# A change to a kernel

A Trainium2 kernel in raw Bass. Each change is traced through the code before it is run; then its result is given, and at the end why.

## The inputs

From the reference program:

~~~python
D_MODEL = 1024
BATCH = 1
SEQ = 256
DEPTH = 2
GRID_W = 64
CTX_LEN = 256
HEAD_DIM = 64
EPS = 1e-6
NEG = -1e30
FOURIER_WIDTH = D_MODEL // 2
FOURIER_GROUPS = 4
FOURIER_GROUP_CH = FOURIER_WIDTH // FOURIER_GROUPS
WIN_Q_HEADS = (D_MODEL // 2) // HEAD_DIM
WIN_KV_HEADS = 2
WIN_RADIUS = 128
WIN_BLOCK = 128
EV_IN_WIDTH = FOURIER_WIDTH + (WIN_Q_HEADS + 2 * WIN_KV_HEADS) * HEAD_DIM
EV_OUT_WIDTH = FOURIER_WIDTH + WIN_Q_HEADS * HEAD_DIM
NA_HEADS = D_MODEL // HEAD_DIM
NA_KH = 8
NA_KW = 16
ROPE_THETA = 10000.0
ROPE_FREQS = HEAD_DIM // 4
D_FF = ((8 * D_MODEL // 3 + 255) // 256) * 256
N_EVEN = (DEPTH + 1) // 2
N_ODD = DEPTH // 2
DEPTH_2 = 1
N_META = 16
D_HY = 512
HY_GROUPS = 8
HY_SHORT = 3
HY_EMB = 33
HY_BANDS = (HY_EMB - 1) // 2
HY_FFN = 64
HY_TARGET = 1e-2
HY_DECAY_HI = 0.3
HY_DECAY_LO = 1.5
D_RG = 1024
RG_HEADS = 8
RG_HEAD_DIM = D_RG // RG_HEADS
RG_CONV = 4
RG_C = 8.0
PEER_HEADS = 8
N_KEYS = 128
N_EXPERTS = N_KEYS * N_KEYS
D_KEY = 256
def setup_inputs(seed=0):
    out = dict(first_inputs(seed))
    for name, value in second_inputs(seed + 1).items():
        if name != "x":
            out[name + "_2"] = value
    return out
def setup_inputs(seed=0):
    import zlib
    import numpy as np
    out = dict(_drawn_inputs(seed))
    spreads = {}
    factors = {'norm1_g': 5.924,
     'norm2_g': 3.662,
     'ev_q_norm': 8.0,
     'ev_k_norm': 8.0,
     'ev_sink': 8.0,
     'od_q_norm': 8.0,
     'od_k_norm': 8.0,
     'od_rel_bias': 8.0,
     'g_final_2': 24.985,
     'b_gate_2': 54.832,
     'hy_freq_2': 37.477,
     'rg_gate_b_2': 200.0,
     'g_ffn_2': 200.0,
     'meta_2': 8.0,
     'g_mix_2': 8.0,
     'hy_conv_b_2': 8.0,
     'hy_w1_2': 2.699,
     'hy_b1_2': 2.699,
     'hy_w2_2': 2.814,
     'hy_b2_2': 3.702,
     'hy_w3_2': 2.704,
     'hy_b3_2': 3.581,
     'rg_conv_b_2': 64.0,
     'rg_gate_w_2': 18.192,
     'rg_lambda_2': 60.672}
    for name, (base, spread) in spreads.items():
        noise = np.random.default_rng([zlib.crc32(name.encode()), seed]).standard_normal(out[name].shape)
        drawn = base * np.exp(spread * noise) if base else spread * noise
        out[name] = __import__('jax').numpy.asarray(drawn.astype(out[name].dtype))
    for name, factor in factors.items():
        out[name] = (out[name] * factor).astype(out[name].dtype)
    return out
~~~

## The kernel

This version passes the check below. Parts that the changes do not touch are left out, as marked.

~~~python
from contextlib import ExitStack
import numpy as np
import concourse.bass as bass
from concourse import mybir
F32 = mybir.dt.float32
F32R = mybir.dt.float32r
U32 = mybir.dt.uint32
ALU = mybir.AluOpType
ACT = mybir.ActivationFunctionType
AX = mybir.AxisListType.X
P = 128
D = 1024
DC = D // P
L = 256
C = 256
T = L + C
QT = L // P
FF = 2816
FC = FF // P
# ... lines 20 to 23 left out
LT = META + L
# ... lines 25 to 31 left out
KEYS = 128
PH = 8
TOPK = 16
RING = 6
PARTS = 3
# ... lines 37 to 39 left out
STREAM = [("ada0a", 16), ("ev_in", 10), ("ada0b", 32), ("ada1a", 16), ("ev_out", 8), ("ffn_gu0", 2 * FC), ("ffn_d0", FC),
          ("od_in", 24), ("ada1b", 32), ("od_out", 8), ("ffn_gu1", 2 * FC), ("ffn_d1", FC),
          ("w_in2a", 16), ("rg_gate0", 2), ("w_in2b", 12), ("rg_gate1", 2), ("w_in2c", 16), ("rg_out", 8),
          ("hy_out", 4), ("w_out2", 8), ("wq", 16), ("peer", 2 * KEYS)]
SLOT = {}
_at = 0
for _n, _c in STREAM:
# ... lines 47 to 52 stand in the diff
TILE = {}
_at = 0
for _n, _c in TILES:
    TILE[_n] = _at
    _at += _c
# ... lines 58 to 62 left out
for _n, _c in PARAMS:
# ... lines 64 to 67 left out
H0 = 4096
P0 = 8192
SQ0 = 20480
R0 = 26624
# ... lines 72 to 74 left out
COS0 = 40960
SIN0 = 41472
MASKO0 = 41984
SMALL0 = 42496
# ... lines 79 to 111 left out
TAIL0 = 32768
# ... lines 113 to 115 left out
for _n, _c in SMALLS:
# ... lines 117 to 126 left out
NSMALL = SP0 + 96 - SMALL0
ATT = [dict(pairs=4, qt=4), dict(pairs=8, qt=2)]
UNITS = 32
# ... lines 130 to 142 stand in the diff
        bank = [ctx.enter_context(nc.psum_tensor(f"bank{i}", [P, 512], F32)) for i in range(8)]
        def sem(name):
            return ctx.enter_context(nc.semaphore(name))
        def view(at, *dims, parts=P):
            n = int(np.prod(dims))
            if at >= SMALL0:
                v = small_zone[0:parts, at - SMALL0:at - SMALL0 + n]
            elif at >= TAIL0:
                assert at + n <= SMALL0
                v = tail_zone[0:parts, at - TAIL0:at - TAIL0 + n]
            else:
                assert at + n <= TAIL0
                v = main_zone[0:parts, at:at + n]
            if len(dims) == 2:
                return v.rearrange("p (a b) -> p a b", a=dims[0])
            if len(dims) == 3:
                return v.rearrange("p (a b c) -> p a b c", a=dims[0], b=dims[1])
            if len(dims) == 4:
                return v.rearrange("p (a b c d) -> p a b c d", a=dims[0], b=dims[1], c=dims[2])
            return v
        def small(name):
            return view(SMALL0 + SM[name], dict(SMALLS)[name])
        def par(name, i, parts=P):
            return view(PAR0 + PAR[name] + i, 1, parts=parts)
        ident, ones, block64, perm, iota = (small(n) for n in ("ident", "ones", "block", "perm", "iota"))
        landed = [sem(f"weights_landed{r}") for r in range(RING)]
        blocks_used = sem("weight_blocks_used")
        params_in = sem("params_in")
        x_in = sem("x_in")
        even_in = sem("even_tables_in")
        bias_in = sem("bias_in")
        hyena_in = sem("hyena_tables_in")
        meta_in = sem("meta_tokens_in")
# ... lines 176 to 184 left out
        scaled_ready = sem("scaled_ready")
        normed = sem("normed")
        x_ready = sem("x_ready")
        tile_ready = sem("tile_ready")
        tile_free = sem("tile_free")
# ... lines 190 to 198 left out
        qk_normed = sem("qk_normed")
        rot_ready = sem("rotated_ready")
        rot_read = sem("rotated_read")
        cos_ready = sem("cos_part_ready")
# ... lines 203 to 210 left out
        rsum_ready = sem("rsum_reciprocal_ready")
        probs_ready = sem("probs_ready")
# ... lines 213 to 215 left out
        o_copied = sem("attention_out_copied")
# ... lines 217 to 252 left out
        oh1 = sem("first_one_hot_ready")
        oh2 = sem("second_one_hot_ready")
# ... lines 255 to 260 stand in the diff
        parts_begun = sem("expert_blocks_begun")
        w_hi = sem("weight_high_parts")
        w_lo = sem("weight_low_parts")
# ... lines 264 to 274 left out
        out_done = sem("out_done")
        X = view(X0, DC, T)
# ... lines 277 to 284 stand in the diff
        silu_c = view(CS_0, DC, 2)
        PR = view(PR0, 44, LT)
        norms = [
            dict(src=X, n=T, out=H, sq=view(SQ0, DC, T), layer=0, which=0),
            dict(src=X, n=T, out=H, sq=view(SQ0, DC, T), layer=0, which=1),
            dict(src=X, n=T, out=H, sq=view(SQ0, DC, T), layer=1, which=0),
            dict(src=X[:, :, 0:L], n=L, out=H[:, :, 0:L], sq=view(SQ0, DC, L), layer=1, which=1),
# ... lines 292 to 294 left out
        def halves(n):
            return [(0, L, 0), (L, T, 1)][:n // L]
        projections = [view(P0, 10, T), view(P0, 24, T)]
# ... lines 298 to 300 left out
        att_e = view(SQ0 + 1040, 2, 520)
        att_pt = view(SQ0 + 2080, 2, 4, P)
        mask_e = view(MASKE0, 4, T)
        bias = view(BIAS0, QT, 16, L)
        mask_o = view(MASKO0, QT, L)
        stat = view(ST0, 4, 2 * UNITS)
# ... lines 307 to 318 left out
        def evacuated(eng, name, count):
            eng.wait_ge(tile_free, TILE[name] + count)
# ... lines 321 to 353 stand in the diff
            sp.wait_ge(out_done, 16 * QT)
        @block.tensor
        def _(pe):
            def weights(s, i=None):
                v = 16 * (s // RING + 1)
                pe.wait_ge(landed[s % RING], v if i is None else i * 16 + v)
                return ring[:, (s % RING) * 1024:(s % RING + 1) * 1024].rearrange("p (k m) -> p k m", k=8)
            def bank_of(n, i=None):
                if n >= LB:
                    pe.wait_ge(tile_free, n - LB + 1 if i is None else i * RING + (n - LB + 1))
                return bank[n % LB]
            def project(name, count, rhs, w, start=0, until=None):
                s0, n0 = SLOT[name], TILE[name]
                def tile(j, i=None):
                    wb = weights(s0 + j, i)
                    o = bank_of(n0 + j, i)
                    for k in range(DC):
                        mm = pe.matmul(o[:, 0:w], wb[:, k, :], rhs[:, k, :], start=(k == 0), stop=(k == DC - 1))
                        if k == 0:
                            mm.then_inc(blocks_used, 1)
                    mm.then_inc(tile_ready, 1)
                if start or until:
                    for j in range(start, until or count):
                        tile(j)
                    return
                rounds = count // RING
                if rounds >= 2:
                    with pe.Fori(0, rounds) as i:
                        for j in range(RING):
                            tile(j, i)
                    rest = range(rounds * RING, count)
                else:
                    rest = range(count)
                for j in rest:
                    tile(j)
            def packed(name, tiles, chunks, rhs, w):
                for m in range(tiles):
                    o = bank_of(TILE[name] + m)
                    for k in range(chunks):
                        b = m * chunks + k
                        if b % 8 == 0:
                            wb = weights(SLOT[name] + b // 8)
                        mm = pe.matmul(o[:, 0:w], wb[:, b % 8, :], rhs(m, k), start=(k == 0), stop=(k == chunks - 1))
                        if b % 8 == 0:
                            mm.then_inc(blocks_used, 1)
                    mm.then_inc(tile_ready, 1)
            def ada(name, j, col, signal=False):
                wb = weights(SLOT[name] + j)
# ... lines 402 to 463 left out
            def v_turn(l):
                pr = projections[l]
                c0, n, done = [(9, 1, 0), (16, 8, 1)][l]
# ... lines 467 to 473 left out
            def attention(l):
# ... lines 475 to 489 left out
                def turn(i):
                    pe.wait_ge(probs_ready, u0 + i + 1)
# ... lines 492 to 497 left out
                def values(i):
                    pair, qt, half = us[i]
                    pe.wait_ge(pt_copied, u0 + i + 1)
                    if i >= 2:
                        pe.wait_ge(o_copied, u0 + i - 1)
# ... lines 503 to 506 left out
                for i in range(UNITS + 3):
                    if i < UNITS:
                        scores(i)
                        n = len(fill[l])
                        for f in fill[l][i * n // UNITS:(i + 1) * n // UNITS]:
                            ada(*f)
                    if 0 <= i - 2 < UNITS:
                        turn(i - 2)
# ... lines 515 to 526 stand in the diff
                ada("ada0a", j, 2 * j, j == 15)
            norm(0)
            pe.wait_ge(normed, 1)
            project("ev_in", 10, H, T)
# ... lines 531 to 539 left out
            pe.wait_ge(normed, 3)
# ... lines 541 to 550 left out
            pe.wait_ge(normed, 5)
# ... lines 552 to 559 left out
            def rg_gates(d):
                pe.wait_ge(xc_ready, d + 1)
                name = f"rg_gate{d}"
                for m in range(16):
                    o = bank_of(TILE[name] + m)
                    if m % 8 == 0:
                        wb = weights(SLOT[name] + m // 8)
# ... lines 567 to 573 left out
            def dft(n):
                kind, f = n // 3, n % 3
                src = [ut, ut, ks[:, 0], ks[:, 1]][kind]
# ... lines 577 to 678 left out
            gate_tokens()
            with pe.Fori(1, L // 16) as i:
# ... lines 681 to 690 stand in the diff
                                       start=(k == 0 and n == 0), stop=(k == DC - 1 and n == 2))
                        if k == 0 and n == 0:
                            mm.then_inc(parts_begun, 1)
# ... lines 694 to 704 stand in the diff
                mm.then_inc(acc_ready if last else ev_used, 1)
            up(0, 0)
# ... lines 707 to 709 left out
            with pe.Fori(1, KEYS // 3) as i:
# ... lines 711 to 718 left out
        def _(act):
            links = [0]
            def link(ins):
                links[0] += 1
                ins.then_inc(act_chain, 1)
                act.wait_ge(act_chain, links[0])
            def norm(k):
# ... lines 726 to 728 left out
                elif k == 4:
                    act.wait_ge(x_ready, 1)
                    act.wait_ge(meta_in, 16)
                else:
                    evacuated(act, ["ev_out", "ffn_d0", "od_out", "", "w_out2"][k - 1], DC)
# ... lines 734 to 740 stand in the diff
                            shift = MOD[:, d["layer"], 24 * d["which"] + c, s:s + 1]
                            last = act.activation(d["out"][:, c, a:b], d["out"][:, c, a:b], ACT.Identity, bias=shift)
                    last.then_inc(normed, 1)
            def tile(name, j):
                act.wait_ge(tile_ready, TILE[name] + j + 1)
                return bank[(TILE[name] + j) % LB]
# ... lines 747 to 754 left out
            def v_copy(l):
                act.wait_ge(qk_ready, l + 1)
                n, done = [(1, 0), (8, 1)][l]
                for j in range(n):
                    act.wait_ge(vt_ready, done + j + 1)
                    act.activation(V[l][:, :, j, :], bank[2 + (done + j) % 2][:, :].rearrange("p (k n) -> p k n", k=4),
                                   ACT.Copy).then_inc(vt_copied, 1)
            def attention(l):
                u0 = l * UNITS
                for i in range(UNITS + 2):
                    if i < UNITS:
                        act.wait_ge(rowmax_ready, u0 + i + 1)
                        if i >= 2:
                            act.wait_ge(pt_ready, u0 + i - 1)
                        act.activation(att_e[:, i % 2, 0:T + 1], att_s[:, i % 2, 0:T + 1], ACT.Exp,
                                       bias=stat[:, 1, u0 + i:u0 + i + 1],
                                       accum_out=stat[:, 2, u0 + i:u0 + i + 1]).then_inc(exp_ready, 1)
                    j = i - 2
                    if 0 <= j < UNITS:
                        act.wait_ge(pt_ready, u0 + j + 1)
                        if j >= 2:
# ... lines 776 to 787 stand in the diff
            for j in range(10):
                b = tile("ev_in", j)
                last = act.activation(projections[0][:, j, :], b[:, :], ACT.Copy)
                last.then_inc(tile_free, 1)
            for u in range(9):
                if u < 8:
# ... lines 794 to 796 left out
                    act.activation(view(SQ0 + 4096 + 512 * (u % 2), 512), bank[4 + u % 2][:, :], ACT.Copy).then_inc(f1_copied, 1)
                if u >= 1:
                    v = u - 1
                    act.wait_ge(f2_ready, v + 1)
                    act.activation(H[:, v // 2, (v % 2) * L:(v % 2 + 1) * L], bank[6 + v % 2][:, 0:L], ACT.Copy).then_inc(f2_copied, 1)
            qk_norm(0)
# ... lines 803 to 809 stand in the diff
                last = act.activation(projections[1][:, j, :], b[:, :], ACT.Copy)
                last.then_inc(tile_free, 1)
            qk_norm(1)
# ... lines 813 to 819 stand in the diff
            ut, uf, kf = view(UT0, 3, HY), view(UF0, 2, 3, HY), view(KF0, 2, 3, HY)
            def split2(a, b):
                for j in range(a, b):
                    name, first = [("w_in2a", 0), ("w_in2b", 16), ("w_in2c", 28)][(j >= 16) + (j >= 28)]
                    p = tile(name, j - first)[:, 0:LT]
# ... lines 825 to 832 left out
                    last.then_inc(tile_free, 1)
            def gate_tiles(d):
                if d == 1:
                    act.wait_ge(scanned, 1)
                for m in range(16):
                    p = tile(f"rg_gate{d}", m)[:, 0:LT]
                    act.activation([RG, IG][m // 8][:, m % 8, :], p, ACT.Sigmoid,
                                   bias=par("rgb", 16 * d + m)).then_inc(tile_free, 1)
# ... lines 841 to 856 left out
            sp = view(SP0, 6, 16)
# ... lines 858 to 878 left out
            for m in range(DC):
                p = tile("rg_out", m)
                act.activation(MG[:, m, :], p[:, 0:L], ACT.Copy).then_inc(tile_free, 1)
            for tt in range(3):
                act.wait_ge(ut_ready, tt + 1)
                act.activation(ut[0:TTW[tt], tt, :], bank[6 + tt % 2][0:TTW[tt], :], ACT.Copy).then_inc(ut_copied, 1)
# ... lines 885 to 888 left out
            act.wait_ge(normed, 6)
            for j in range(16):
                b = tile("wq", j)
                last = act.activation(q[:, j, :], b[:, 0:L], ACT.Copy)
                last.then_inc(tile_free, 1)
            s = view(S0, 8, 512)
            for n in range(8):
                act.wait_ge(ks_ready, n + 1)
                act.activation(s[:, n, :], bank[4 + n % 2][:, :], ACT.Copy).then_inc(ks_copied, 1)
# ... lines 898 to 900 left out
            for n, at in enumerate((E1T0, E2T0, GT0)):
                act.wait_ge(picks_t, n + 1)
                act.activation(view(at, L), bank[4 + n][:, 0:L], ACT.Copy).then_inc(picks_copied, 1)
            gates = view(0, KEYS, L)
            act.wait_ge(n2_split, 1)
            with act.Fori(0, L // 16) as i:
                for g in range(4):
                    act.wait_ge(gate_psum, i * 4 + (g + 1))
                    act.activation(gates[:, :, bass.ds(i * 16 + 4 * g, 4)].rearrange("p e t -> p t e"),
# ... lines 910 to 945 stand in the diff
                act.wait_ge(ysq_ready, n + 1)
            act.wait_ge(yvar_ready, 1)
            act.activation(stat[:, 1, 0:QT], stat[:, 1, 0:QT], ACT.Sqrt).then_inc(ystd_ready, 1)
        @block.vector
        def _(dve):
            links = [0]
            def link(ins):
                links[0] += 1
                ins.then_inc(dve_chain, 1)
                dve.wait_ge(dve_chain, links[0])
# ... lines 956 to 959 left out
            def stt(o, a, s, b, op0, op1):
                return dve.scalar_tensor_tensor(out=o, in0=a, scalar=s, in1=b, op0=op0, op1=op1)
            def tt_(o, a, b, op):
                return dve.tensor_tensor(o, a, b, op)
            def mods(l, which):
                a, b = [(0, 16), (16, 48)][which]
                dve.wait_ge(ada_ready, 2 * l + which + 1)
# ... lines 967 to 972 left out
            def norm(k):
# ... lines 974 to 976 left out
                ts(rstd[:, 0:n], bank[6][:, 0:n], 1.0 / D, EPS, ALU.mult, ALU.add).then_inc(var_ready, 1)
                dve.wait_ge(std_ready, k + 1)
# ... lines 979 to 990 stand in the diff
            def qk_norm(l):
                base = sum(QKN[:l])
                for j, (c, w, off) in enumerate(qk_chunks(l)):
                    dve.wait_ge(qk_sums, base + j + 1)
                    ts(view(R0 + off, w), bank[4 + (base + j) % 2][:, 0:w], 1.0 / HD, EPS, ALU.mult, ALU.add).then_inc(qk_sums_read, 1)
# ... lines 996 to 1004 left out
                last.then_inc(qk_normed, 1)
# ... lines 1006 to 1010 left out
                dve.wait_ge(cos_ready, 1)
                tt_(projections[0][:, 4:9, :], view(R0, 5, T), view(SQ0, 5, T), ALU.add).then_inc(qk_ready, 1)
            def attention(l):
                u0 = l * UNITS
                us = list(units(l))
                if l == 1:
                    dve.wait_ge(exp_ready, UNITS)
                    link(dve.memset(att_s[:, :, T:T + 1], NEG))
                for i in range(UNITS + 3):
                    if i < UNITS:
                        pair, qt, half = us[i]
                        s = att_s[:, i % 2]
                        b = bank[i % 2]
                        dve.wait_ge(scores_ready, u0 + i + 1)
                        if i >= 2:
                            dve.wait_ge(exp_ready, u0 + i - 1)
                        if l == 0:
                            dve.tensor_copy(s[:, T:T + 1], par("sink", pair + 4 * half))
                            last = stt(s[:, 0:T], b[:, 0:T], HD ** -0.5, mask_e[:, qt, :], ALU.mult, ALU.add)
                        else:
                            if i == 0:
                                dve.wait_ge(bias_masked, 1)
                            ts(s[:, L:T], b[:, L:T], HD ** -0.5, None, ALU.mult)
                            last = stt(s[:, 0:L], b[:, 0:L], HD ** -0.5, bias[:, qt, 2 * pair + half, :], ALU.mult, ALU.add)
                        last.then_inc(scores_read, 1)
                        dve.wait_ge(scores_read, u0 + i + 1)
                        u = u0 + i
                        link(dve.tensor_reduce(stat[:, 0, u:u + 1], s[:, 0:T + 1], AX, ALU.max))
                        ts(stat[:, 1, u:u + 1], stat[:, 0, u:u + 1], -1.0, None, ALU.mult).then_inc(rowmax_ready, 1)
                    j = i - 1
                    if 0 <= j < UNITS:
                        dve.wait_ge(exp_ready, u0 + j + 1)
                        dve.reciprocal(stat[:, 3, u0 + j:u0 + j + 1], stat[:, 2, u0 + j:u0 + j + 1]).then_inc(rsum_ready, 1)
                    j = i - 3
                    if 0 <= j < UNITS:
                        pair, qt, half = us[j]
                        h = slice(64 * half, 64 * half + 64)
                        dve.wait_ge(o_ready, u0 + j + 1)
                        dve.tensor_copy(H[h, MIXC[l] + pair, qt * P:(qt + 1) * P], bank[4 + j % 2][h, 0:P]).then_inc(o_copied, 1)
            def residual(name, l, chunk, w):
                for m in range(DC):
                    b = tile(name, m)
# ... lines 1053 to 1064 stand in the diff
            qk_norm(0)
            attention(0)
            mods(0, 1)
# ... lines 1068 to 1083 stand in the diff
            sp = view(SP0, 6, 16)
            lam = view(PAR0 + PAR["rlam"], 16)
            link(ts(sp[:, 0, :], lam, -1.0, None, ALU.mult))
            tt_(sp[:, 0, :], sp[:, 0, :], lam, ALU.min).then_inc(lam_neg, 1)
            dve.wait_ge(lam_exp, 1)
            link(ts(sp[:, 2, :], sp[:, 1, :], 2.0, None, ALU.add))
# ... lines 1090 to 1124 left out
            def rg_scan(d):
                dve.wait_ge(mult_ready, d + 1)
                first = slice(0, 1) if d == 0 else slice(LT - 1, LT)
# ... lines 1128 to 1273 left out
            tt_(GV, GV, GS.unsqueeze(2).broadcast_to([P, NP, TOPK]), ALU.mult).then_inc(picks_ready, 1)
            link(dve.tensor_copy(n2p[:, 0], N2))
            tt_(n2p[:, 1], N2, n2p[:, 0].bitcast(F32), ALU.subtract).then_inc(n2_split, 1)
# ... lines 1277 to 1280 left out
            def rows(i=None):
                def col(v, j, n=1):
                    return v[:, j:j + n] if i is None else v[:, bass.ds(i * 16 + j, n)]
                for g in range(2):
                    if i is not None:
                        dve.wait_ge(gate_psum, i * 4 + (2 * g - 2))
                    tt_(one2[:, 8 * g:8 * g + OWN2, :], col(e2, 8 * g, OWN2).unsqueeze(2).broadcast_to([P, OWN2, P]),
                        iota.unsqueeze(1).broadcast_to([P, OWN2, P]), ALU.is_equal).then_inc(oh2, 1)
# ... lines 1289 to 1291 left out
            with dve.Fori(1, L // 16) as i:
                rows(i)
# ... lines 1294 to 1304 stand in the diff
                g = gates[:, e, :] if i is None else gates[:, bass.ds(i * 3 + e, 1), :].rearrange("p a t -> p (a t)")
                tt_(p, p, g, ALU.mult).then_inc(a_full, 1)
                dve.wait_ge(a_full, e + 1 if i is None else i * 3 + (e + 1))
                if i is not None:
                    dve.wait_ge(ev_used, i * 3 + (e - 2))
                elif e >= 3:
                    dve.wait_ge(ev_used, e - 2)
# ... lines 1312 to 1333 stand in the diff
            dve.wait_ge(ystd_ready, 1)
            link(dve.reciprocal(stat[:, 1, 0:QT], stat[:, 1, 0:QT]))
# ... lines 1336 to 1342 left out
        def _(pool):
            pool.dma_start(view(SMALL0, NSM), t["smalls"][:, :]).then_inc(params_in, 16)
            pool.dma_start(view(PAR0, NPAR), t["params"][:, :]).then_inc(params_in, 16)
            pool.dma_start(X[:, :, 0:L], t["xT"].rearrange("(c p) n -> p c n", p=P)).then_inc(x_in, 16)
            pool.dma_start(X[:, :, L:T], t["ctxT"].rearrange("(c p) n -> p c n", p=P)).then_inc(x_in, 16)
            pool.dma_start(view(DFTE0, 1280), t["dft_even"][:, :]).then_inc(even_in, 16)
# ... lines 1349 to 1354 stand in the diff
                    r0 = 3 - (2 * qt + qr)
                    pool.dma_start(bias[64 * qr:64 * qr + 64, qt, :, :],
                                   t["rel_bias"][:, :, r0 * 64:(r0 + 4) * 64].rearrange("h q k -> q h k")).then_inc(bias_in, 16)
            pool.wait_ge(bias_in, 16 * 5)
            for qt in range(QT):
# ... lines 1360 to 1377 stand in the diff
            pool.dma_start(view(FSIN0, 3 * FQ), t["dft_sin"][:, :]).then_inc(hyena_in, 16)
            pool.dma_start(view(ICOS0, 3 * LT), t["idft_cos"][:, :]).then_inc(hyena_in, 16)
            pool.dma_start(view(ISIN0, 3 * LT), t["idft_sin"][:, :]).then_inc(hyena_in, 16)
            pool.dma_start(view(KF0, 2 * 3 * HY), t["decay"][:, :]).then_inc(hyena_in, 16)
            pool.dma_start(view(FILT0, LT, parts=EMB), t["hyena_z"][:, :]).then_inc(hyena_in, 16)
            pool.dma_start(view(FILT0 + LT, HF, parts=EMB), t["hy_w1"][:, :]).then_inc(hyena_in, 16)
            pool.dma_start(view(FILT0 + LT + HF, HF, parts=HF), t["hy_w2"][:, :]).then_inc(hyena_in, 16)
            pool.dma_start(view(FILT0 + LT + 2 * HF, 2 * HY, parts=HF + 1), t["hy_w3"][:, :]).then_inc(hyena_in, 16)
            pool.wait_ge(hyena_done, 1)
            pool.dma_start(view(KEYT0, 16 * KEYS), t["keysT"][:, :]).then_inc(keys_in, 16)
# ... lines 1388 to 1468 left out
    return dict(smalls=smalls, rope_cos=cos, rope_sin=sin, dft_even=dft_even, mask_even=mask_even,
                mask_odd=np.ascontiguousarray(mask_odd), dft_cos=rows(np.cos(a), FQ), dft_sin=rows(np.sin(a), FQ),
                idft_cos=rows(((np.cos(a) * wf) / N).T, LT), idft_sin=rows(((np.sin(a) * wf) / N).T, LT),
                decay=np.concatenate([rows(dec, HY), rows(decb, HY)], 1), hyena_z=z.T.astype(f))
# ... lines 1473 to 1479 left out
def layout(x):
# ... lines 1481 to 1486 left out
    parts = {
# ... lines 1488 to 1503 left out
    stream = np.empty((NSLOTS, P, 1024), np.float32)
    for name, count in STREAM:
# ... lines 1506 to 1531 left out
    return dict(
        stream=stream, params=params, xT=x["x"][0].T, ctxT=x["ctx"][0].T, metaT=x["meta_2"].T, rel_bias=rb,
# ... lines 1534 to 1552 left out
~~~

## The check

Each version is built for the chip and then run in the instruction-level simulator with its race detector on. The run must end, and the outputs must be finite and agree with the reference within bounds. A version can fail by a data race, a semaphore race, a deadlock, NaN or inf, wrong values, a read of memory that it has not written, or a refusal by the build. The simulator fills memory that was never written with NaN and refuses most reads of bytes that still belong to an earlier tile.

## Change 1, to the kernel above

~~~diff
--- before.py
+++ after.py
@@ -47,6 +47,16 @@
     SLOT[_n] = _at
     _at += _c
 NSLOTS = _at
+SPLIT = ("ffn_gu0", "ffn_d0", "ffn_gu1", "ffn_d1", "peer")
+ORD = {}
+KIND = []
+_n = [0, 0]
+for _name, _c in STREAM:
+    _k = _name in SPLIT
+    ORD[_name] = _n[_k]
+    for _i in range(_c):
+        KIND.append((_k, _n[_k], _name, _i))
+        _n[_k] += 1
 TILES = [("ev_in", 10), ("ev_out", 8), ("ffn_gu0", 2 * FC), ("ffn_d0", 8), ("od_in", 24), ("od_out", 8),
          ("ffn_gu1", 2 * FC), ("ffn_d1", 8), ("w_in2a", 16), ("rg_gate0", 16), ("w_in2b", 12),
          ("rg_gate1", 16), ("w_in2c", 16), ("rg_out", 8), ("hy_out", 8), ("w_out2", 8), ("wq", 16)]
@@ -130,13 +140,22 @@
 def build(nc, t, out):
     with ExitStack() as ctx:
         small_zone = ctx.enter_context(nc.sbuf_tensor("small_zone", [P, NSMALL], F32))
-        main_zone = ctx.enter_context(nc.sbuf_tensor("main_zone", [P, TAIL0], F32))
         ring = ctx.enter_context(nc.sbuf_tensor("weight_ring", [P, RING * 1024], F32))
-        with nc.sbuf_tensor("tail_zone", [P, SMALL0 - TAIL0], F32) as tail_zone:
-            pass
+        with nc.sbuf_tensor("main_zone", [P, TAIL0], F32) as main_zone:
+            with nc.sbuf_tensor("tail_zone", [P, SMALL0 - TAIL0], F32) as tail_zone:
+                pass
+        with nc.sbuf_tensor("residual_place", [P, H0], F32):
+            with nc.sbuf_tensor("ffn_in_parts", [P, 2 * DC * T], F32R) as ffn_in_parts:
+                with nc.sbuf_tensor("ffn_hidden_parts", [P, 2 * FC * T], F32R) as ffn_hidden_parts:
+                    with nc.sbuf_tensor("ffn_w_parts", [P, PARTS * 2 * 1024], F32R) as ffn_w_parts:
+                        pass
+        ctx.enter_context(nc.sbuf_tensor("gates_place", [P, TAIL0], F32))
         n2_parts = ctx.enter_context(nc.sbuf_tensor("n2_parts", [P, 2 * DC * L], F32R))
         w_parts = ctx.enter_context(nc.sbuf_tensor("w_parts", [P, PARTS * 2 * 1024], F32R))
         a_parts = ctx.enter_context(nc.sbuf_tensor("a_parts", [P, 3 * 2 * L], F32R))
+        fin = ffn_in_parts[:, :].rearrange("p (h c n) -> p h c n", h=2, c=DC)
+        fhid = ffn_hidden_parts[:, :].rearrange("p (h c n) -> p h c n", h=2, c=FC)
+        fwp = ffn_w_parts[:, :].rearrange("p (r h n) -> p r h n", r=PARTS, h=2)
         n2p = n2_parts[:, :].rearrange("p (h c n) -> p h c n", h=2, c=DC)
         wp = w_parts[:, :].rearrange("p (r h n) -> p r h n", r=PARTS, h=2)
         ap_ = a_parts[:, :].rearrange("p (r h n) -> p r h n", r=3, h=2)
@@ -255,6 +274,7 @@
         e2_staged = sem("second_keys_staged")
         gate_psum = sem("expert_gates_summed")
         gate_copied = sem("expert_gates_copied")
+        fin_hi = sem("ffn_input_high_parts")
         seeded = sem("residual_in_sum")
         oh2_pool = sem("second_one_hot_of_gpsimd")
         n2_split = sem("expert_input_split")
@@ -277,8 +297,9 @@
         H = view(H0, DC, T)
         HR = view(HR0, DC, LT)
         N2 = view(N20, DC, L)
-        hidden = view(P0, FC, T)
-        gate_act = view(SQ0, 2, T)
+        ffn_raw = view(24576, DC, T)
+        gate_act = view(COS0, 2, T)
+        TERMS = ((0, 0), (0, 1), (1, 0))
         rstd = view(RS0, T)
         MOD = view(MOD0, 2, 48, 2)
         GA = view(GA0, 2, 2, DC, 2)
@@ -321,33 +342,35 @@
         block = ctx.enter_context(nc.Block())
         @block.sync
         def _(sp):
-            def load(s, i=None):
-                src = t["stream"][s, :, :] if i is None else t["stream"][bass.ds(i * RING + s, 1), :, :].rearrange("a p n -> p (a n)")
-                sp.dma_start(ring[:, (s % RING) * 1024:(s % RING + 1) * 1024], src).then_inc(landed[s % RING], 16)
+            def load(s):
+                sp.dma_start(ring[:, (s % RING) * 1024:(s % RING + 1) * 1024], t["stream"][s, :, :]).then_inc(landed[s % RING], 16)
             for s in range(RING):
                 load(s)
-            first = SLOT["peer"]
-            rounds = first // RING
-            with sp.Fori(1, rounds) as i:
-                for s in range(RING):
-                    sp.wait_ge(blocks_used, i * RING + (s + 2 - RING))
-                    load(s, i)
-            for s in range(rounds * RING, first + RING):
-                if s < first + RING - 1:
-                    sp.wait_ge(blocks_used, s + 2 - RING)
-                else:
-                    evacuated(sp, "wq", 16)
-                load(s)
-            count = 2 * KEYS - RING
-            with sp.Fori(0, count // RING) as i:
-                for j in range(RING):
-                    sp.wait_ge(w_lo, i * RING + (j + 1))
-                    s = first + RING + j
-                    src = t["stream"][bass.ds(i * RING + s, 1), :, :].rearrange("a p n -> p (a n)")
-                    sp.dma_start(ring[:, (s % RING) * 1024:(s % RING + 1) * 1024], src).then_inc(landed[s % RING], 16)
-            for j in range(count // RING * RING, count):
-                sp.wait_ge(w_lo, j + 1)
-                load(first + RING + j)
+            def release(s):
+                split, n, name, i = KIND[s - RING]
+                if split:
+                    return w_lo, n + 1
+                if KIND[s - RING + 1][0]:
+                    return tile_free, TILE[name] + dict(TILES)[name]
+                return blocks_used, n + 2
+            s = RING
+            while s < NSLOTS:
+                sem_, v = release(s)
+                run = 1
+                while s + run < NSLOTS and release(s + run) == (sem_, v + run):
+                    run += 1
+                if run < 2 * RING:
+                    sp.wait_ge(sem_, v)
+                    load(s)
+                    s += 1
+                    continue
+                with sp.Fori(0, run // RING) as i:
+                    for j in range(RING):
+                        sp.wait_ge(sem_, i * RING + (v + j))
+                        src = t["stream"][bass.ds(i * RING + (s + j), 1), :, :].rearrange("a p n -> p (a n)")
+                        r = (s + j) % RING
+                        sp.dma_start(ring[:, r * 1024:(r + 1) * 1024], src).then_inc(landed[r], 16)
+                s += run // RING * RING
             for tt in range(QT):
                 sp.wait_ge(out_ready, tt + 1)
                 sp.dma_start(out[0, tt * P:(tt + 1) * P, :], view(Y0 + tt * D, D)).then_inc(out_done, 16)
@@ -515,12 +538,43 @@
                     if 0 <= i - 3 < UNITS:
                         values(i - 3)
                 pe.wait_ge(o_copied, u0 + UNITS)
+            def split_block(n, i=None):
+                pe.wait_ge(w_lo, n + 1 if i is None else i * RING + (n + 1))
+                return fwp[:, n % PARTS].rearrange("p h (k m) -> p h k m", k=DC)
             def gate_up(l, w):
                 pe.wait_ge(normed, 2 * l + 2)
-                project(f"ffn_gu{l}", 2 * FC, H[:, :, 0:w], w)
+                name = f"ffn_gu{l}"
+                def tile(j, i=None):
+                    wb = split_block(ORD[name] + j, i)
+                    o = bank_of(TILE[name] + j, i)
+                    for k in range(DC):
+                        for n, (hw, hx) in enumerate(TERMS):
+                            mm = pe.matmul(o[:, 0:w], wb[:, hw, k, :], fin[:, hx, k, 0:w],
+                                           start=(k == 0 and n == 0), stop=(k == DC - 1 and n == 2))
+                            if k == 0 and n == 0:
+                                mm.then_inc(parts_begun, 1)
+                    mm.then_inc(tile_ready, 1)
+                rounds = 2 * FC // RING
+                with pe.Fori(0, rounds) as i:
+                    for j in range(RING):
+                        tile(j, i)
+                for j in range(rounds * RING, 2 * FC):
+                    tile(j)
             def down(l, w):
                 evacuated(pe, f"ffn_gu{l}", 2 * FC)
-                packed(f"ffn_d{l}", DC, FC, lambda m, k: hidden[:, k, 0:w], w)
+                name = f"ffn_d{l}"
+                for m in range(DC):
+                    o = bank_of(TILE[name] + m)
+                    for k in range(FC):
+                        b = m * FC + k
+                        if b % 8 == 0:
+                            wb = split_block(ORD[name] + b // 8)
+                        for n, (hw, hx) in enumerate(TERMS):
+                            mm = pe.matmul(o[:, 0:w], wb[:, hw, b % 8, :], fhid[:, hx, k, 0:w],
+                                           start=(k == 0 and n == 0), stop=(k == FC - 1 and n == 2))
+                            if b % 8 == 0 and n == 0:
+                                mm.then_inc(parts_begun, 1)
+                    mm.then_inc(tile_ready, 1)
             pe.wait_ge(params_in, 32)
             pe.wait_ge(cond_ready, 1)
             for j in range(16):
@@ -681,10 +735,10 @@
                 gate_tokens(i)
             pe.wait_ge(gate_copied, L // 4)
             pe.wait_ge(n2_split, 1)
-            TERMS = ((0, 0), (0, 1), (1, 0))
+            B = ORD["peer"]
             def up(e, b, i=None):
-                pe.wait_ge(w_lo, b + 1 if i is None else i * RING + (b + 1))
-                w = wp[:, b % PARTS].rearrange("p h (k m) -> p h k m", k=DC)
+                pe.wait_ge(w_lo, B + b + 1 if i is None else i * RING + (B + b + 1))
+                w = wp[:, (B + b) % PARTS].rearrange("p h (k m) -> p h k m", k=DC)
                 for k in range(DC):
                     for n, (hw, hx) in enumerate(TERMS):
                         mm = pe.matmul(bank[e % 3][:, 0:L], w[:, hw, k, :], n2p[:, hx, k, :],
@@ -694,11 +748,11 @@
                 mm.then_inc(eu_ready, 1)
             def spread(e, b, i=None, last=False):
                 pe.wait_ge(ea_ready, e + 1 if i is None else i * 3 + (e + 1))
-                pe.wait_ge(w_lo, b + 1 if i is None else i * RING + (b + 1))
+                pe.wait_ge(w_lo, B + b + 1 if i is None else i * RING + (B + b + 1))
                 for n in range(4):
                     for m, (ha, hw) in enumerate(TERMS):
                         mm = pe.matmul(acc[n][:, :], ap_[:, e % 3, ha, (n // 2) * P:(n // 2 + 1) * P],
-                                       wp[:, b % PARTS, hw, (n % 2) * 512:(n % 2 + 1) * 512], start=False,
+                                       wp[:, (B + b) % PARTS, hw, (n % 2) * 512:(n % 2 + 1) * 512], start=False,
                                        stop=(last and m == 2), skip_group_check=True)
                         if n == 0 and m == 0:
                             mm.then_inc(parts_begun, 1)
@@ -734,7 +788,14 @@
                 act.activation(d["sq"], d["src"], ACT.Square).then_inc(squares_ready, 1)
                 act.wait_ge(var_ready, k + 1)
                 act.activation(rstd[:, 0:d["n"]], rstd[:, 0:d["n"]], ACT.Sqrt).then_inc(std_ready, 1)
-                if k < 4:
+                if k in (1, 3):
+                    act.wait_ge(scaled_ready, k + 1)
+                    for c in range(DC):
+                        for a, b, s in halves(d["n"]):
+                            last = act.activation(fin[:, 0, c, a:b], ffn_raw[:, c, a:b], ACT.Identity,
+                                                  bias=MOD[:, d["layer"], 24 + c, s:s + 1])
+                    last.then_inc(fin_hi, 1)
+                elif k < 4:
                     act.wait_ge(scaled_ready, k + 1)
                     for c in range(DC):
                         for a, b, s in halves(d["n"]):
@@ -776,12 +837,29 @@
                             act.wait_ge(o_ready, u0 + j - 1)
                         act.activation(att_pt[:, j % 2], bank[2 + j % 2][:, :].rearrange("p (k n) -> p k n", k=4),
                                        ACT.Copy).then_inc(pt_copied, 1)
-            def silu(l, w):
+            def high(name, b, i=None, parts=None):
+                s, n = SLOT[name] + b, ORD[name] + b
+                v = 16 * (s // RING + 1)
+                act.wait_ge(landed[s % RING], v if i is None else i * 16 + v)
+                if n >= PARTS:
+                    act.wait_ge(parts_begun, n - PARTS + 2 if i is None else i * RING + (n - PARTS + 2))
+                parts = fwp if parts is None else parts
+                act.activation(parts[:, n % PARTS, 0, :], ring[:, (s % RING) * 1024:(s % RING + 1) * 1024],
+                               ACT.Copy).then_inc(w_hi, 1)
+            def ffn(l, w):
+                name = f"ffn_gu{l}"
+                for b in range(PARTS):
+                    high(name, b)
                 for m in range(FC):
-                    b = tile(f"ffn_gu{l}", 2 * m)
+                    b = tile(name, 2 * m)
                     if m >= 2:
-                        evacuated(act, f"ffn_gu{l}", 2 * (m - 1))
+                        evacuated(act, name, 2 * (m - 1))
                     act.activation(gate_act[:, m % 2, 0:w], b[:, 0:w], ACT.Silu).then_inc(silu_ready, 1)
+                    for b in (2 * m + 3, 2 * m + 4):
+                        if b < 2 * FC:
+                            high(name, b)
+                for b in range(FC):
+                    high(f"ffn_d{l}", b)
             act.wait_ge(params_in, 32)
             act.activation(silu_c, view(PAR0 + PAR["c"], DC, 2), ACT.Silu).then_inc(cond_ready, 1)
             norm(0)
@@ -803,7 +881,7 @@
             v_copy(0)
             attention(0)
             norm(1)
-            silu(0, T)
+            ffn(0, T)
             norm(2)
             for j in range(24):
                 b = tile("od_in", j)
@@ -813,7 +891,7 @@
             v_copy(1)
             attention(1)
             norm(3)
-            silu(1, L)
+            ffn(1, L)
             norm(4)
             XC, RG, IG, TG = (view(a, RC, LT) for a in (XC0, RG0, IG0, TG0))
             hid = view(HID0, 4, LT)
@@ -910,36 +988,26 @@
                                    bank[g][:, :].rearrange("p (t e) -> p t e", t=4), ACT.Copy).then_inc(gate_copied, 1)
             act.wait_ge(gate_copied, L // 4)
             s0 = SLOT["peer"]
-            def high(b, i=None):
-                s = s0 + b
-                v = 16 * (s // RING + 1)
-                act.wait_ge(landed[s % RING], v if i is None else i * 16 + v)
-                if b >= PARTS:
-                    act.wait_ge(parts_begun, b - PARTS + 2 if i is None else i * RING + (b - PARTS + 2))
-                elif i is not None:
-                    act.wait_ge(parts_begun, i * RING + (b - PARTS + 2))
-                act.activation(wp[:, b % PARTS, 0, :], ring[:, (s % RING) * 1024:(s % RING + 1) * 1024],
-                               ACT.Copy).then_inc(w_hi, 1)
             def gelu(e, i=None):
                 act.wait_ge(eu_ready, e + 1 if i is None else i * 3 + (e + 1))
                 b = bank[e % 3][:, 0:L]
                 act.activation(b, b, ACT.Gelu_apprx_tanh).then_inc(gelu_ready, 1)
-            high(0)
+            high("peer", 0, None, wp)
             for e in range(3):
-                high(2 * e + 1)
+                high("peer", 2 * e + 1, None, wp)
                 gelu(e)
-                high(2 * e + 2)
+                high("peer", 2 * e + 2, None, wp)
             with act.Fori(1, KEYS // 3) as i:
                 for e in range(3):
-                    high(2 * e + 1, i)
+                    high("peer", 2 * e + 1, i, wp)
                     gelu(e, i)
-                    high(2 * e + 2, i)
+                    high("peer", 2 * e + 2, i, wp)
             e = KEYS // 3 * 3
-            high(2 * e + 1)
+            high("peer", 2 * e + 1, None, wp)
             gelu(e)
-            high(2 * e + 2)
+            high("peer", 2 * e + 2, None, wp)
             gelu(e + 1)
-            high(2 * KEYS - 1)
+            high("peer", 2 * KEYS - 1, None, wp)
             act.wait_ge(acc_ready, 1)
             for n in range(4):
                 act.activation(view(FS0, 512), bank[4 + n][:, :], ACT.Square, accum_out=stat[:, 0, n:n + 1]).then_inc(ysq_ready, 1)
@@ -979,12 +1047,20 @@
                 link(dve.reciprocal(rstd[:, 0:n], rstd[:, 0:n]))
                 for c in range(DC):
                     if k < 4:
+                        o = ffn_raw if k in (1, 3) else d["out"]
                         for a, b, s in halves(n):
-                            last = stt(d["out"][:, c, a:b], d["src"][:, c, a:b], GA[:, d["layer"], d["which"], c, s:s + 1],
+                            last = stt(o[:, c, a:b], d["src"][:, c, a:b], GA[:, d["layer"], d["which"], c, s:s + 1],
                                        rstd[:, a:b], ALU.mult, ALU.mult)
                     else:
                         last = stt(d["out"][:, c, :], d["src"][:, c, :], par(d["gain"], c), rstd[:, 0:n], ALU.mult, ALU.mult)
                 last.then_inc(scaled_ready if k < 4 else normed, 1)
+                if k in (1, 3):
+                    dve.wait_ge(fin_hi, k // 2 + 1)
+                    for c in range(DC):
+                        for a, b, s in halves(n):
+                            last = stt(fin[:, 1, c, a:b], ffn_raw[:, c, a:b], MOD[:, d["layer"], 24 + c, s:s + 1],
+                                       fin[:, 0, c, a:b].bitcast(F32), ALU.add, ALU.subtract)
+                    last.then_inc(normed, 1)
             def tile(name, j):
                 dve.wait_ge(tile_ready, TILE[name] + j + 1)
                 return bank[(TILE[name] + j) % LB]
@@ -1053,12 +1129,36 @@
                     for a, e, s in halves(w):
                         last = stt(X[:, m, a:e], b[:, a:e], MOD[:, l, chunk + m, s:s + 1], X[:, m, a:e], ALU.mult, ALU.add)
                     last.then_inc(tile_free, 1)
-            def hidden_mul(l, w):
+            def low(name, b, i=None, parts=None):
+                s, n = SLOT[name] + b, ORD[name] + b
+                dve.wait_ge(w_hi, n + 1 if i is None else i * RING + (n + 1))
+                parts = fwp if parts is None else parts
+                tt_(parts[:, n % PARTS, 1, :], ring[:, (s % RING) * 1024:(s % RING + 1) * 1024],
+                    parts[:, n % PARTS, 0, :].bitcast(F32), ALU.subtract).then_inc(w_lo, 1)
+            def ffn(l, w):
+                name = f"ffn_gu{l}"
+                for b in range(PARTS):
+                    low(name, b)
                 for m in range(FC):
-                    b = tile(f"ffn_gu{l}", 2 * m + 1)
+                    if 2 * m + 3 < 2 * FC:
+                        low(name, 2 * m + 3)
+                    p = tile(name, 2 * m + 1)[:, 0:w]
                     dve.wait_ge(silu_ready, l * FC + m + 1)
-                    last = tt_(hidden[:, m, 0:w], gate_act[:, m % 2, 0:w], b[:, 0:w], ALU.mult)
-                    last.then_inc(tile_free, 2)
+                    link(tt_(p, gate_act[:, m % 2, 0:w], p, ALU.mult))
+                    link(dve.tensor_copy(fhid[:, 0, m, 0:w], p))
+                    tt_(fhid[:, 1, m, 0:w], p, fhid[:, 0, m, 0:w].bitcast(F32), ALU.subtract).then_inc(tile_free, 2)
+                    if 2 * m + 4 < 2 * FC:
+                        low(name, 2 * m + 4)
+                name, done = f"ffn_d{l}", 0
+                for m in range(DC):
+                    until = min(FC, (FC * (m + 1) - 1) // 8 + 3)
+                    for b in range(done, until):
+                        low(name, b)
+                    done = until
+                    b = tile(name, m)
+                    for a, e, s in halves(w):
+                        last = stt(X[:, m, a:e], b[:, a:e], MOD[:, l, 40 + m, s:s + 1], X[:, m, a:e], ALU.mult, ALU.add)
+                    last.then_inc(tile_free, 1)
             dve.wait_ge(params_in, 32)
             mods(0, 0)
             norm(0)
@@ -1068,16 +1168,14 @@
             mods(1, 0)
             residual("ev_out", 0, 16, T)
             norm(1)
-            hidden_mul(0, T)
-            residual("ffn_d0", 0, 40, T)
+            ffn(0, T)
             norm(2)
             qk_norm(1)
             attention(1)
             mods(1, 1)
             residual("od_out", 1, 16, L)
             norm(3)
-            hidden_mul(1, L)
-            residual("ffn_d1", 1, 40, L)
+            ffn(1, L)
             evacuated(dve, "ffn_d1", DC)
             dve.tensor_copy(HR[:, :, META:LT], X[:, :, 0:L]).then_inc(x_ready, 1)
             norm(4)
@@ -1294,11 +1392,6 @@
             gates = view(0, KEYS, L)
             dve.wait_ge(gate_copied, L // 4)
             s0 = SLOT["peer"]
-            def low(b, i=None):
-                s = s0 + b
-                dve.wait_ge(w_hi, b + 1 if i is None else i * RING + (b + 1))
-                tt_(wp[:, b % PARTS, 1, :], ring[:, (s % RING) * 1024:(s % RING + 1) * 1024],
-                    wp[:, b % PARTS, 0, :].bitcast(F32), ALU.subtract).then_inc(w_lo, 1)
             def activate(e, i=None):
                 p = bank[e % 3][:, 0:L]
                 dve.wait_ge(gelu_ready, e + 1 if i is None else i * 3 + (e + 1))
@@ -1312,22 +1405,22 @@
                 dve.tensor_copy(ap_[:, e % 3, 0, :], p).then_inc(a_hi, 1)
                 dve.wait_ge(a_hi, e + 1 if i is None else i * 3 + (e + 1))
                 tt_(ap_[:, e % 3, 1, :], p, ap_[:, e % 3, 0, :].bitcast(F32), ALU.subtract).then_inc(ea_ready, 1)
-            low(0)
+            low("peer", 0, None, wp)
             for e in range(3):
-                low(2 * e + 1)
+                low("peer", 2 * e + 1, None, wp)
                 activate(e)
-                low(2 * e + 2)
+                low("peer", 2 * e + 2, None, wp)
             with dve.Fori(1, KEYS // 3) as i:
                 for e in range(3):
-                    low(2 * e + 1, i)
+                    low("peer", 2 * e + 1, i, wp)
                     activate(e, i)
-                    low(2 * e + 2, i)
+                    low("peer", 2 * e + 2, i, wp)
             e = KEYS // 3 * 3
-            low(2 * e + 1)
+            low("peer", 2 * e + 1, None, wp)
             activate(e)
-            low(2 * e + 2)
+            low("peer", 2 * e + 2, None, wp)
             activate(e + 1)
-            low(2 * KEYS - 1)
+            low("peer", 2 * KEYS - 1, None, wp)
             dve.wait_ge(ysq_ready, 4)
             link(tt_(stat[:, 1, 0:QT], stat[:, 0, 0:4:2], stat[:, 0, 1:4:2], ALU.add))
             ts(stat[:, 1, 0:QT], stat[:, 1, 0:QT], 1.0 / D, EPS, ALU.mult, ALU.add).then_inc(yvar_ready, 1)
@@ -1349,6 +1442,17 @@
             pool.dma_start(view(MASKE0, 4 * T), t["mask_even"][:, :]).then_inc(even_in, 16)
             pool.dma_start(view(COS0, T), t["rope_cos"][:, :]).then_inc(even_in, 16)
             pool.dma_start(view(SIN0, T), t["rope_sin"][:, :]).then_inc(even_in, 16)
+            pool.wait_ge(even_in, 16 * 4)
+            pool.wait_ge(qk_normed, 1)
+            pool.tensor_tensor(view(R0, 5, T), projections[0][:, 4:9, :],
+                               view(COS0, T).unsqueeze(1).broadcast_to([P, 5, T]), ALU.mult).then_inc(cos_ready, 1)
+            def attention(l):
+                for i in range(UNITS):
+                    pool.wait_ge(rsum_ready, l * UNITS + i + 1)
+                    e = att_e[:, i % 2, 0:T]
+                    pool.tensor_scalar(e, e, stat[:, 3, l * UNITS + i:l * UNITS + i + 1], None, ALU.mult).then_inc(probs_ready, 1)
+            attention(0)
+            evacuated(pool, "ffn_d0", DC)
             pool.dma_start(view(MASKO0, QT * L), t["mask_odd"][:, :]).then_inc(bias_in, 16)
             for qt in range(QT):
                 for qr in range(2):
@@ -1360,18 +1464,8 @@
                 last = pool.tensor_tensor(bias[:, qt], bias[:, qt],
                                           mask_o[:, qt, :].unsqueeze(1).broadcast_to([P, 16, L]), ALU.add)
             last.then_inc(bias_masked, 1)
-            pool.wait_ge(even_in, 16 * 4)
-            pool.wait_ge(qk_normed, 1)
-            pool.tensor_tensor(view(R0, 5, T), projections[0][:, 4:9, :],
-                               view(COS0, T).unsqueeze(1).broadcast_to([P, 5, T]), ALU.mult).then_inc(cos_ready, 1)
-            def attention(l):
-                for i in range(UNITS):
-                    pool.wait_ge(rsum_ready, l * UNITS + i + 1)
-                    e = att_e[:, i % 2, 0:T]
-                    pool.tensor_scalar(e, e, stat[:, 3, l * UNITS + i:l * UNITS + i + 1], None, ALU.mult).then_inc(probs_ready, 1)
-            attention(0)
             attention(1)
-            pool.wait_ge(o_copied, 2 * UNITS)
+            evacuated(pool, "ffn_d1", DC)
             pool.dma_start(HR[:, :, 0:META], t["metaT"].rearrange("(c p) n -> p c n", p=P)).then_inc(meta_in, 16)
             pool.wait_ge(x_ready, 1)
             pool.dma_start(view(FCOS0, 3 * FQ), t["dft_cos"][:, :]).then_inc(hyena_in, 16)
~~~

### Trace

1. Hunks in order.
- Tables: adds `SPLIT`, `ORD`, `KIND`.
- Allocation: new nesting with `ffn_in_parts`, `ffn_hidden_parts`, `ffn_w_parts`, `gates_place`.
- Semaphore: adds `fin_hi`.
- Views: `ffn_raw` at 24576, `gate_act` at `COS0`.
- SP: loads driven by `release(s)`, waiting on `w_lo`, `tile_free` or `blocks_used`.
- PE: `gate_up` and `down` take three F32R terms from `fwp`, `fin`, `fhid`; peer indices shift by `B`.
- ACT: norms 1 and 3 write `fin[:, 0]`; adds `high` and `ffn`.
- DVE: norms 1 and 3 write `ffn_raw` and `fin[:, 1]`; adds `low` and `ffn`.
- Pool: rope and `attention(0)` move ahead of the bias loads, which follow `ffn_d0`; the meta load waits for `ffn_d1`.

2. Space, in words from the base of `main_zone`.
- `main_zone` is 0..32768 and the tail 32768..42496.
- After `residual_place` (4096), `fin` is 8192 words, 4096..12288. `fhid` is 2·22·512 = 22528, 12288..34816. `fwp` is 6144, 34816..40960, ending exactly at `COS0`.
- `gate_act` is 40960..41984, ending at `MASKO0`.
- Peer buffers are 32768..36864, ..43008, ..44544.
- The old maximum was also 32768 + 11776 = 44544 beside the ring, so the total does not grow. Both `view` assertions hold: 28672 ≤ 32768 and 41984 ≤ 42496.

3. Overlaps at norm 1. Is anything under `fin` or `ffn_raw` still read?
- `H` (4096..8192) is read by `ev_out`; ACT first does `evacuated(act, "ev_out", DC)`.
- 8192..12288 held projections of attention 0, finished by `pe.wait_ge(o_copied, u0 + UNITS)` before `ev_out`.
- `fhid[:, 1]` starts at 23552 and crosses `ffn_raw`. DVE writes it only after `tile(name, 1)`, and PE reaches that tile after `normed` 2, signalled by the last `ffn_raw` reader. ACT's read is covered by `fin_hi`.
- `X0`, `RS0`, `MOD0` and `BIAS0` are on unseen lines.

4. Norm counts. Norm 0 gives `normed` 1 from ACT, norm 1 gives 2 from DVE, norm 2 gives 3 and norm 3 gives 4; `gate_up` waits 2 and 4. `fin_hi` is awaited at k//2+1 = 1 and 2, one increment each. The low part is (raw + MOD) − high with the same column, 24 + c, that ACT used as bias. The values agree.

5. SP, first run. s = 6 gives `KIND[0]`, `blocks_used` ≥ 2, as before. There are 82 unsplit blocks before the FFN, so s−6 = 0..80 is a run of 81: 13 trips of six, then three singles. s−6 = 81 is the last `ev_out` block, waiting `tile_free` ≥ 10+8 = 18. Then 66 split blocks wait `w_lo` 1..66, 11 trips. The next, ordinal 82, waits `blocks_used` 84, met by the second `od_in` block. A ring place is r = (s+j)%6 and stays fixed per trip. When the next block's first matmul completes, the earlier block's reads are over, since the Trainium skill's TensorE page says MATMULs start and complete in program order.

6. Is a split ring block overwritten early? `low` waits for `w_hi`, reads the ring and increments `w_lo`; SP waits for ordinal + 1. Both readers are covered.

7. `fwp` reuse. Block n replaces n−3 and waits `parts_begun` ≥ n−1, meaning n−2 has begun, so n−3 is finished. At the second FFN, 66 waits 65 and 67 waits 66, already met. 68 waits 67, which needs block 66 begun: PE needs `w_lo` 67 and `normed` 4, and DVE issues `low` 66 before it needs `w_hi` 69. No cycle there.

8. Gate/up progress.
- ACT makes 0, 1, 2, then Silu of tile 0, then 3 (block 1 begun) and 4 (block 2 begun). DVE makes 0, 1, 2, 3, multiplies pair 0, then 4.
- In trip m, ACT's block 2m+4 needs block 2m+2 begun; its low part is the end of DVE trip m−1, and its high part the end of ACT trip m−1.
- At m = 20 both stop at 43; m = 21 adds none. PE runs 7·6 tiles, then 42 and 43. In the loop the part n%3 repeats every six. The bank needs `LB` to divide 6, as `project` does; `LB` is unseen.

9. Down progress. Could DVE prepare too many blocks before freeing a tile? For m = 0, `until` = 21//8+3 = 5: low 4 needs block 2 begun, at k = 16 of tile 0. For m = 1, `until` = 8: low 7 needs block 5, at b = 40, inside tile 1 (22..43). For m = 2, `until` = 11 needs block 8 at b = 64, inside 44..65. At m = 7, `min` gives 22. All begin inside the tile PE is running, which needs no release from the same trip. This closes.

10. `gate_act` and PSUM.
- ACT reuses a half only after `evacuated(act, name, 2 * (m - 1))`.
- DVE waits `silu_ready` l·22+m+1, multiplies in place with one PSUM input and a 4-byte output, links, copies to `fhid[:, 0]`, links, subtracts, then frees both tiles by 2.
- ACT's bank 2m and DVE's 2m+1 differ, and the free comes after both. `evacuated(pe, ...)` therefore covers both halves of `fhid`.
- COS and SIN were last read before `qk_ready` 1, well before Silu.

11. Pool order. Does the moved load starve anyone? `attention(0)` depends only on `rsum_ready`; the four `even_in` loads are issued first. Bias loads wait `tile_free` ≥ 18+44+8 = 70, when PE has finished with `fhid` and `fwp`. `bias_in` is 1+4 = 5 loads, matching 16·5. DVE waits `bias_masked` in attention 1. ACT rewrites `fwp` only after `od_out` is evacuated, past the last bias read. The removed `o_copied` wait is implied by `ffn_d1` evacuated.

12. Peer. `ORD["peer"]` = 132, a multiple of 3. PE waits `w_lo` 133+b on slot (132+b)%3, matching `low`. `high` of block 2 now waits `parts_begun` ≥ 133, block 0 begun, and stands after `gelu(0)`, which already needs it. Loop steps of RING match two blocks per expert and three experts. SP's wait before the last unsplit place is `wq` evacuated, as before.

13. Operands. `fwp`, `fin` and `fhid` are all F32R on PE, written by ACT or DVE in that dtype and re-read with `bitcast(F32)`, the same legal forms as in the peer part. Widths 512 and 256 fit a bank. Module loops leave `_at` reset before `TILES`.

14. Weighing. No printed line gives a fault. The riskiest new access is the bias DMA over the FFN parts, closed by `evacuated(pool, "ffn_d0", DC)`; next is `fhid` over `ffn_raw`, closed by the `normed` wait. What remains is placement on unseen lines. The forecast is that the version passes.

Verdict before the run: it passes the check (chance of passing: 82 in 100).

### Result

The version passed the check.

## Why change 1 passed

A near version failed with a data race:

~~~text
RaceCondition: Single-core race (core 0)
WRITE(ffn_w_parts) without proper synchronization with prior op WRITE(tail_zone) that updates meta_tokens_in to 16, but this WRITE only waited on meta_tokens_in >= 0. The prior op is SDMA packets on SWDGE queue 0 (qPoolDynamic) engines 0,1,2,3,4,5,6,7,8,9,10,11,12,13,14,15 (#13 on engine 0).
Prior Instruction I-10320 :  PL DMACopy wait:S[attention_out_copied]>=64 out=[dt.float32@tail_zone_set+7552:[[9728, 128], [272, 8], [1, 16]]] in=[dt.float32@in_metaT_set:[[16, 128], [2048, 8], [1, 16]]] queue=qPoolDynamic mode=Copy oob_is_err=True cce_op=AluOpType.bypass single_packet=False ant_dge_precooked=False  update:S[meta_tokens_in]+=16
[cut]
~~~

From that version to this one:

~~~diff
--- before.py
+++ after.py
@@ -1466,5 +1466,5 @@
             last.then_inc(bias_masked, 1)
             attention(1)
-            pool.wait_ge(o_copied, 2 * UNITS)
+            evacuated(pool, "ffn_d1", DC)
             pool.dma_start(HR[:, :, 0:META], t["metaT"].rearrange("(c p) n -> p c n", p=P)).then_inc(meta_in, 16)
             pool.wait_ge(x_ready, 1)
~~~

The easiest place to break was the meta-token load, `pool.dma_start(HR[:, :, 0:META], ...)`. Before the change, `o_copied` at 64 was enough there. Now the layer-1 FFN still uses that memory after attention.

The message prints `tail_zone_set+7552`, row step 272 and 8 rows of 16. From `TAIL0` = 32768, `HR` spans 40320..42496, which ends exactly at `SMALL0`. `ffn_w_parts` spans 34816..40960, and `gate_act` 40960..41984. The meta columns 40320..40336, 40592..40608 and 40864..40880 fall in the low half (39936..40960) of part 2, which `low` rewrites on DVE. The next four rows fall in `gate_act`, and the last, 42224..42240, falls in the place of `mask_o`.

In the near version the load waited only for `S[attention_out_copied]>=64`, with no order against those writes. The detector named the load and a `WRITE(ffn_w_parts)`. The second instruction is cut off; DVE's `low` of a part-2 block is likely.

`evacuated(pool, "ffn_d1", DC)` now waits for `tile_free` 146 + 8 = 154. DVE raises it only after the last down tile, when every layer-1 part has been written and read and `gate_act` is finished. `norm(4)` still waits for `meta_in`. The rule, that these two writes to the same bytes need an ordering wait, comes from the message; the addresses come from the code and the message. The pass settles only the simulator, and a chip run is not run.

The trace in hindsight. The forecast was right, but its reasons only partly cover the real risk. Step 11 noted that "The removed `o_copied` wait is implied by `ffn_d1` evacuated", which is true, yet it never placed `HR` or asked why the wait had to be later. Step 14 ranked the bias DMA as riskiest, while the near run shows that the meta load depends on its new wait. The recounts hold: 13 trips plus three, 66 split blocks, 70 for the bias wait, and down limits 5, 8 and 11. Steps 3, 8 and 11 leaned on left-out lines for `X0`, `RS0`, `MOD0`, `LB` and `BIAS0`. The pass settles those doubts for the simulator only.

To carry over. When a change overlays new buffers on a zone, place every DMA destination in that zone by address and check that its wait covers the last access of the new buffers before the loaded data is used, not only that of the old ones.
